# A change to a kernel

A Trainium2 kernel in Tile for eight cores. Each change is traced through the code before it is run; then its result is given, and at the end why.

## The inputs

From the reference program:

~~~python
D_MODEL = 1024
BATCH = 1
SEQ = 256
DEPTH = 1
N_META = 16
S5_GROUP = 16
S5_GROUPS = 32
S5_WIDTH = S5_GROUP * S5_GROUPS
S5_STATE = 64
DT_MIN = 0.001
DT_MAX = 0.1
HG_HEADS = 4
HG_HEAD_DIM = 128
HG_WIDTH = HG_HEADS * HG_HEAD_DIM
CHUNK = 64
N_BRANCH = 2
IN_WIDTH = S5_WIDTH + 4 * HG_WIDTH + N_BRANCH * D_MODEL
IN_SPLITS = (S5_WIDTH, S5_WIDTH + HG_WIDTH, S5_WIDTH + 2 * HG_WIDTH,
             S5_WIDTH + 3 * HG_WIDTH, S5_WIDTH + 4 * HG_WIDTH)
N_EXPERTS = 32
TOP_K = 4
D_EXPERT = D_MODEL
SWIGLU_ALPHA = 1.702
SWIGLU_LIMIT = 7.0
MOE_BLOCK = 256
EPS = 1e-6
kernel_name = "hybrid_s5_hgrn2_moe_meta"
~~~

The reference program's inputs, by name, type and shape, before any split over the cores:

~~~text
x: bfloat16 [1, 256, 1024]
meta_tokens: bfloat16 [16, 1024]
norm1_gain: bfloat16 [1, 1024]
w_in: bfloat16 [1, 1024, 4608]
s5_lambda_re: bfloat16 [1, 32, 64]
s5_lambda_im: bfloat16 [1, 32, 64]
s5_log_dt: bfloat16 [1, 32]
s5_b_re: bfloat16 [1, 32, 64, 16]
s5_b_im: bfloat16 [1, 32, 64, 16]
s5_c_re: bfloat16 [1, 32, 16, 64]
s5_c_im: bfloat16 [1, 32, 16, 64]
s5_d: bfloat16 [1, 32, 16]
s5_w_glu: bfloat16 [1, 512, 512]
hgrn_lb_logits: bfloat16 [2, 512]
hgrn_norm_gain: bfloat16 [1, 512]
w_branch_s5: bfloat16 [1, 512, 1024]
w_branch_hgrn: bfloat16 [1, 512, 1024]
w_out: bfloat16 [1, 1024, 1024]
norm2_gain: bfloat16 [1, 1024]
w_router: bfloat16 [1, 1024, 32]
b_router: bfloat16 [1, 32]
w_gate_up: bfloat16 [1, 32, 1024, 2048]
b_gate_up: bfloat16 [1, 32, 2048]
w_down: bfloat16 [1, 32, 1024, 1024]
b_down: bfloat16 [1, 32, 1024]
final_norm_gain: bfloat16 [1024]
~~~

## The kernel

This version passes the check below.

~~~python
import contextlib
import math
import numpy as np
import concourse.bass as bass
from concourse import mybir
ALL = ("core_a", "core_b", "hbm")
F32 = mybir.dt.float32
BF16 = mybir.dt.bfloat16
I32 = mybir.dt.int32
U8 = mybir.dt.uint8
AF = mybir.ActivationFunctionType
OP = mybir.AluOpType
AX = mybir.AxisListType
CAP = 64
REST = 256 - CAP
RING1 = 11
RING2 = 3
T = 272
MAGIC = 12582912.0
TWO_PI = 6.2831845
MSG2 = 130
def input_shard_spec():
    return {
        "w_gate_up": (None, ALL, None, None),
        "w_down": (None, ALL, None, None),
        "b_gate_up": (None, ALL, None),
        "b_down": (None, None, ALL),
        "s5_lambda_re": (None, ALL, None),
        "s5_lambda_im": (None, ALL, None),
        "s5_log_dt": (None, ALL),
        "s5_b_re": (None, ALL, None, None),
        "s5_b_im": (None, ALL, None, None),
        "s5_c_re": (None, ALL, None, None),
        "s5_c_im": (None, ALL, None, None),
        "s5_d": (None, ALL, None),
        "s5_w_glu": (None, None, ALL),
        "w_branch_s5": (None, None, ALL),
        "w_branch_hgrn": (None, None, ALL),
        "w_out": (None, None, ALL),
        "hgrn_norm_gain": (None, ALL),
        "final_norm_gain": (ALL,),
        "norm2_gain": (None, None),
        "w_router": (None, ALL, None),
    }
def _tables():
    p = np.arange(128)
    f = {}
    f["ident"] = np.eye(128)
    f["bmask"] = np.stack([(g == 2 * j + p // 64) for j in range(2) for g in range(4)], 1)
    f["cmaskC"] = np.stack([((p // 16) == 2 * j + g) for j in range(2) for g in range(2)], 1)
    f["cmask"] = np.stack([(p // 32 == c) for c in range(4)], 1)
    off, cols, o = {}, [], 0
    for k, v in f.items():
        off[k] = (o, o + v.shape[1])
        o += v.shape[1]
        cols.append(v.astype(np.float32))
    f32 = np.concatenate(cols, 1)
    i, j = p[None, :], p[:, None]
    u8 = ((j <= i) & (j // 32 == i // 32)).astype(np.uint8)
    ustrict = (j < i).astype(np.float32)
    return f32, off, u8, ustrict
def kernel(tc, ins, outs):
    nc = tc.nc
    out = outs[0]
    f32np, foff, u8np, usnp = _tables()
    t_f32 = nc.inline_tensor(f32np, name="tab_f32")
    t_u8 = nc.inline_tensor(u8np, name="tab_u8")
    t_us = nc.inline_tensor(usnp, name="tab_us")
    V, S, G, PE, SP = nc.vector, nc.scalar, nc.gpsimd, nc.tensor, nc.sync
    def act(out, in_, func, **kw):
        return S.activation(out, in_, func, **kw)
    def tt(out, a, b, op, eng=None):
        return (eng or V).tensor_tensor(out=out, in0=a, in1=b, op=op)
    def ts(out, a, s1, s2, op0, op1=None, eng=None):
        if op1 is None:
            return (eng or V).tensor_scalar(out=out, in0=a, scalar1=s1, scalar2=None, op0=op0)
        return (eng or V).tensor_scalar(out=out, in0=a, scalar1=s1, scalar2=s2, op0=op0, op1=op1)
    def stt(out, a, s, b, op0, op1, **kw):
        return V.scalar_tensor_tensor(out=out, in0=a, scalar=s, in1=b, op0=op0, op1=op1, **kw)
    es = contextlib.ExitStack()
    with es:
        cp = es.enter_context(tc.sbuf_pool(name="const", bufs=1))
        wp = es.enter_context(tc.sbuf_pool(name="wts", bufs=RING1))
        pp = es.enter_context(tc.psum_pool(name="ps", bufs=8))
        def ct(shape, dt, name):
            return cp.tile(shape, dt, name=name)
        def ps(shape, name, dt=F32):
            return pp.tile(shape, dt, name=name, tag="ps")
        y1all = ct([64, 8, 256], BF16, "y1all")
        p2all = ct([128, 8, 256], BF16, "p2all")
        mall = ct([128, 8, 256], BF16, "mall")
        h1all = ct([128, 8, 256], BF16, "h1all")
        lgall = ct([128, 8, 66], F32, "lgall")
        rsall = ct([128, 8, 256], BF16, "rsall")
        h2all = ct([128, 8, MSG2], F32, "h2all")
        exch = [y1all, p2all, mall, h1all, rsall, h2all, lgall]
        es.enter_context(tc.manual_schedule())
        cc = es.enter_context(
            tc.collective(
                replica_groups=[list(range(8))], shared_outs=[t[:] for t in exch], sems=7
            )
        )
        S.preload_act_table_set("exp_and_others")
        xr = ct([128, 2, 1024], BF16, "xr")
        xin = ins["x"][0].rearrange("(t p) c -> t p c", p=128)
        SP.dma_start(out=xr[:, 0], in_=xin[0])
        cf = ct([128, f32np.shape[1]], F32, "cf")
        S.dma_start(out=cf[:], in_=t_f32[:, :])
        SP.dma_start(out=xr[:, 1], in_=xin[1])
        lam_r = ct([128, 2], BF16, "lam_r")
        lam_i = ct([128, 2], BF16, "lam_i")
        ldt = ct([128, 2], BF16, "ldt")
        S.dma_start(out=lam_r[:], in_=ins["s5_lambda_re"][0].rearrange("(j g) p -> (g p) j", j=2))
        S.dma_start(out=lam_i[:], in_=ins["s5_lambda_im"][0].rearrange("(j g) p -> (g p) j", j=2))
        for g in range(2):
            src = ins["s5_log_dt"][0, g : g + 3 : 2].partition_broadcast(64)
            G.dma_start(out=ldt[64 * g : 64 * g + 64, :], in_=src)
        xm = ct([16, 1024], BF16, "xm")
        S.dma_start(out=xm[:], in_=ins["meta_tokens"][:, :])
        gq = ct([16, 128], BF16, "gq")
        S.dma_start(out=gq[0:8], in_=ins["norm1_gain"][0].rearrange("(k p) -> k p", p=128))
        S.dma_start(out=gq[8:16], in_=ins["norm2_gain"][0].rearrange("(k p) -> k p", p=128))
        pid = SP.partition_id()
        pidv = V.partition_id()
        hd = (pid // 2) * 128
        own = pid * 64
        oth = hd + 64 - (pid % 2) * 64
        tcol = ct([128, T], F32, "tcol")
        G.iota(tcol[:], pattern=[[1, T]], base=0, channel_multiplier=0, allow_small_or_imprecise_dtypes=True)
        def C(name):
            a, b = foff[name]
            return cf[:, a:b]
        esA = contextlib.ExitStack()
        sp = esA.enter_context(tc.sbuf_pool(name="work", bufs=1))
        def wt(shape, dt, name, tag=None):
            return sp.tile(shape, dt, name=name, tag=tag or name)
        wi = wt([128, 8, 768], BF16, "wi", tag="wi")
        lbl = ct([128, 2], BF16, "lbl")
        SP.dma_start(
            out=lbl[:], in_=ins["hgrn_lb_logits"][:, bass.ds(hd, 128)].rearrange("l c -> c l")
        )
        win = ins["w_in"][0].rearrange("(k p) c -> p k c", p=128)
        segs = [
            (0, own, 64),
            (64, 2048 + own, 64),
            (256, 1024 + hd, 128),
            (128, 512 + hd, 128),
            (640, 1536 + oth, 64),
            (704, 1536 + own, 64),
            (384, 2560 + pid * 128, 128),
            (512, 3584 + pid * 128, 128),
        ]
        for c0, src, n in segs:
            SP.dma_start(out=wi[:, :, c0 : c0 + n], in_=win[:, :, bass.ds(src, n)])
        br = ct([128, 2, 16], BF16, "br")
        bi = ct([128, 2, 16], BF16, "bi")
        G.dma_start(out=br[:], in_=ins["s5_b_re"][0].rearrange("(j g) p h -> (g p) j h", j=2))
        G.dma_start(out=bi[:], in_=ins["s5_b_im"][0].rearrange("(j g) p h -> (g p) j h", j=2))
        cr_ = ct([64, 64], BF16, "cr_")
        ci_ = ct([64, 64], BF16, "ci_")
        G.dma_start(out=cr_[:], in_=ins["s5_c_re"][0].rearrange("g h p -> (g h) p"))
        G.dma_start(out=ci_[:], in_=ins["s5_c_im"][0].rearrange("g h p -> (g h) p"))
        hown = ct([128, 2, 128], BF16, "hown")
        SP.dma_start(
            out=hown[:],
            in_=ins["x"][0][:, bass.ds(pid * 128, 128)].rearrange("(t p) c -> p t c", p=128),
        )
        wglu = ct([64, 8, 64], BF16, "wglu")
        SP.dma_start(out=wglu[:], in_=ins["s5_w_glu"][0].rearrange("(r p) c -> p r c", p=64))
        wb = ct([128, 8, 128], BF16, "wb")
        SP.dma_start(out=wb[0:64], in_=ins["w_branch_s5"][0].rearrange("(r p) c -> p r c", p=64))
        SP.dma_start(out=wb[64:128], in_=ins["w_branch_hgrn"][0].rearrange("(r p) c -> p r c", p=64))
        wo = ct([128, 8, 128], BF16, "wo")
        SP.dma_start(out=wo[:], in_=ins["w_out"][0].rearrange("(r p) c -> p r c", p=128))
        wr = ct([128, 32], BF16, "wr")
        g2o = ct([128, 1], BF16, "g2o")
        brt = ct([128, 32], BF16, "brt")
        bgu = ct([8, 4, 256], BF16, "bgu")
        bdn = ct([32, 128], BF16, "bdn")
        us = ct([128, 128], F32, "us")
        gfo = ct([128, 128], BF16, "gfo")
        SP.dma_start(
            out=g2o[:],
            in_=ins["norm2_gain"][0, bass.ds(pid * 128, 128)].rearrange("(c o) -> c o", o=1),
        )
        def late_loads():
            G.dma_start(out=wr[:], in_=ins["w_router"][0])
            G.dma_start(out=brt[:], in_=ins["b_router"][0].partition_broadcast(128))
            G.dma_start(out=bgu[:], in_=ins["b_gate_up"][0].rearrange("e (j r) -> j e r", j=8))
            G.dma_start(out=bdn[:], in_=ins["b_down"][0])
            G.dma_start(out=us[:], in_=t_us[:, :])
            G.dma_start(out=gfo[:], in_=ins["final_norm_gain"][:].partition_broadcast(128))
        stream, slots = [], []
        def paced(dst, src):
            d = SP.dma_start(out=dst, in_=src)
            if len(stream) >= 4:
                tc.add_manual_dep(
                    d.ins,
                    stream[-4].ins.name,
                    mybir.DependencyInfo(mybir.DependencyClass.Sync, mybir.DependencyReason.DATA),
                    reason="pace",
                )
            stream.append(d)
        def load_slot(i, pool, tag):
            e, q = divmod(i, 6)
            w = pool.tile([128, 4096], BF16, name="w", tag=tag)
            if q < 4:
                v = w[:].rearrange("p (k c) -> p k c", k=2)
                for k in range(2):
                    r = 256 * q + 128 * k
                    for h in range(2):
                        c = slice(1024 * h, 1024 * h + 1024)
                        paced(v[:, k, c], ins["w_gate_up"][0, e, r : r + 128, c])
            elif e < 3:
                v = w[:].rearrange("p (j c) -> p j c", j=4)
                for j in range(4):
                    r = 512 * (q - 4) + 128 * j
                    paced(v[:, j, :], ins["w_down"][0, e, r : r + 128, :])
            else:
                v = w[:].rearrange("p (j c) -> p j c", j=8)
                src = ins["w_down"][0, e].rearrange("(j p) c -> p j c", p=128)
                for j in range(4):
                    paced(
                        v[:, 2 * j : 2 * j + 2, :],
                        src[:, 2 * j : 2 * j + 2, 512 * (q - 4) : 512 * (q - 4) + 512],
                    )
            slots.append(v)
        for i in range(RING1):
            load_slot(i, wp, "w")
        identb = ct([128, 128], BF16, "identb")
        ones = ct([128, 128], BF16, "ones")
        eps = ct([128, 1], F32, "eps")
        rmask = ct([128, T], F32, "rmask")
        warm = ct([128, 512], BF16, "warm")
        V.memset(ones[:], 1.0)
        V.memset(warm[:], 0.0)
        V.memset(eps[:], 1e-6)
        V.memset(rmask[:], 1.0)
        V.memset(rmask[:, 0:1], 0.0)
        V.memset(rmask[:, 16:272].rearrange("p (c l) -> p c l", l=32)[:, :, 0:1], 0.0)
        ssq = ct([128, 3], F32, "ssq")
        V.memset(ssq[:], 1.0)
        mhalf = ct([128, 3], F32, "mhalf")
        mone = ct([128, 3], F32, "mone")
        V.memset(mhalf[:], -0.5)
        V.memset(mone[:], -1.0)
        V.tensor_copy(out=identb[:], in_=C("ident"))
        def warm_at(tile_, n):
            w = tile_[:].rearrange("p a b -> p (a b)")
            for _ in range(n):
                PE.matmul(w, ones[:], warm[:], start=True, stop=True)
        def warm_pe(n):
            w_ps = ps([128, 512], "w_ps")
            for _ in range(n):
                PE.matmul(w_ps[:], ones[:], warm[:], start=True, stop=True)
        warm_pe(12)
        junk = wt([128, 1024], BF16, "junk", tag="x2b")
        junk2 = wt([128, 1024], BF16, "junk2", tag="x2a")
        s_ = {}
        def sm(name, n=2):
            s_[name] = wt([128, n], F32, "s5_" + name)
            return s_[name][:]
        lr, li = lam_r[:], lam_i[:]
        dt, x_, th, e_, tx = sm("dt"), sm("x"), sm("th"), sm("e"), sm("tx")
        tu, nn, tri, trs = sm("tu"), sm("nn"), sm("tri", 6), sm("trs", 6)
        tur = tri[:, 0:2]
        sinw, cosw, shw = trs[:, 0:2], trs[:, 2:4], trs[:, 4:6]
        r1 = ct([128, 3], F32, "r1")
        act(junk[:], xr[:, 0], AF.Square, accum_out=ssq[:, 0:1])
        act(dt, ldt[:], AF.Exp)
        act(junk[0:16], xm[:], AF.Square, accum_out=ssq[0:16, 2:3])
        stt(junk2[:], xr[:, 1], 1.0, xr[:, 1], OP.mult, OP.mult, accum_out=ssq[:, 1:2])
        m_, m2, rec, lrr, lii = sm("m"), sm("m2"), sm("rec"), sm("lrr"), sm("lii")
        lam_ops = [
            lambda: tt(m_, lr, lr, OP.mult),
            lambda: tt(m2, li, li, OP.mult),
            lambda: tt(m_, m_, m2, OP.add),
            lambda: V.reciprocal(out=rec, in_=m_),
            lambda: tt(lrr, lr, rec, OP.mult),
            lambda: tt(lii, li, rec, OP.mult),
        ]
        tri_ops = [
            lambda: tt(x_, lr, dt, OP.mult),
            lambda: tt(th, li, dt, OP.mult),
            lambda: ts(tu, th, 1.0 / (2 * math.pi), None, OP.mult),
            lambda: ts(nn, tu, MAGIC, MAGIC, OP.add, OP.subtract),
            lambda: tt(tur, tu, nn, OP.subtract),
            lambda: ts(tri[:, 4:6], tur, 0.5, None, OP.mult),
            lambda: ts(nn, tur, 0.25, MAGIC, OP.add, OP.add),
            lambda: ts(nn, nn, MAGIC, None, OP.subtract),
            lambda: stt(tri[:, 2:4], tur, 0.25, nn, OP.add, OP.subtract),
        ]
        for i in range(len(tri_ops)):
            for ops in (tri_ops, lam_ops):
                if i < len(ops):
                    ops[i]()
        ts(r1[:], ssq[:], 1.0 / 1024, 1e-6, OP.mult, OP.add, eng=G)
        tt(r1[:], r1[:], mhalf[:, 0:3], OP.pow, eng=G)
        act(e_, x_, AF.Exp)
        act(tx, x_, AF.Tanh, scale=0.5)
        act(trs, tri, AF.Sin, scale=TWO_PI)
        gt_ps = ps([128, 16], "gt_ps", BF16)
        PE.transpose(gt_ps[:], gq[:], identb[0:16, 0:16])
        g12 = ct([128, 16], F32, "g12")
        V.tensor_copy(out=g12[:], in_=gt_ps[:])
        xn = wt([128, 2, 1024], BF16, "xn", tag="x4")
        xnm = wt([16, 1024], BF16, "xnm", tag="x2a")
        ts(xn[:, 0], xr[:, 0], r1[:, 0:1], None, OP.mult)
        ts(xn[:, 1], xr[:, 1], r1[:, 1:2], None, OP.mult)
        ts(xnm[:], xm[:], r1[0:16, 2:3], None, OP.mult)
        ph = wt([128, 4, T], F32, "ph", tag="bigA")
        pn = wt([128, 4, T], F32, "pn", tag="bigB")
        em1 = sm("em1")
        ts(em1, e_, 1.0, None, OP.add, eng=G)
        tt(em1, em1, tx, OP.mult, eng=G)
        rr = sm("rr")
        ts(rr, em1, 1.0, None, OP.add, eng=G)
        nr = sm("nr")
        tt(nr, em1, cosw, OP.mult, eng=G)
        sh2 = sm("sh2")
        tt(sh2, shw, shw, OP.mult, eng=G)
        ts(sh2, sh2, -2.0, None, OP.mult, eng=G)
        tt(nr, sh2, nr, OP.add, eng=G)
        ni = sm("ni")
        tt(ni, rr, sinw, OP.mult, eng=G)
        a1, a2, cre, cim = sm("a1"), sm("a2"), sm("cre"), sm("cim")
        a3, a4 = sm("a3"), sm("a4")
        tt(a1, nr, lrr, OP.mult, eng=G)
        tt(a2, ni, lii, OP.mult, eng=G)
        tt(a3, ni, lrr, OP.mult, eng=G)
        tt(a4, nr, lii, OP.mult, eng=G)
        tt(cre, a1, a2, OP.add, eng=G)
        tt(cim, a3, a4, OP.subtract, eng=G)
        bbr = wt([128, 2, 16], F32, "bbr")
        bbi = wt([128, 2, 16], F32, "bbi")
        tmpb = wt([128, 2, 16], F32, "tmpb")
        tmpc = wt([128, 2, 16], F32, "tmpc")
        def b16(a):
            return a.unsqueeze(2).to_broadcast([128, 2, 16])
        tt(tmpb[:], bi[:], b16(cim), OP.mult, eng=G)
        tt(bbr[:], br[:], b16(cre), OP.mult, eng=G)
        tt(bbr[:], bbr[:], tmpb[:], OP.subtract, eng=G)
        tt(tmpc[:], br[:], b16(cim), OP.mult, eng=G)
        tt(bbi[:], bi[:], b16(cre), OP.mult, eng=G)
        tt(bbi[:], bbi[:], tmpc[:], OP.add, eng=G)
        bd = wt([128, 2, 2, 64], BF16, "bd")
        bm = C("bmask").rearrange("p (j g) -> p j g", j=2)
        for j in range(2):
            for c, src in enumerate((bbr, bbi)):
                tt(
                    bd[:, j, c, :].rearrange("p (g h) -> p g h", g=4),
                    src[:, j, :].unsqueeze(1).to_broadcast([128, 4, 16]),
                    bm[:, j, :].unsqueeze(2).to_broadcast([128, 4, 16]),
                    OP.mult,
                    eng=G,
                )
        dsk = ct([64, 1], BF16, "dsk")
        G.dma_start(out=dsk[:], in_=ins["s5_d"][0].rearrange("g (h o) -> (g h) o", o=1))
        hgain = ct([128, 1], BF16, "hgain")
        G.dma_start(out=hgain[64:128, :], in_=ins["hgrn_norm_gain"][0].rearrange("(c o) -> c o", o=1))
        am = ct([128, 128], U8, "am")
        G.dma_start(out=am[:], in_=t_u8[:, :])
        cx = wt([64, 2, 4, 64], BF16, "cx")
        for c, src in enumerate((cr_, ci_)):
            tt(
                cx[:, c],
                src[:].unsqueeze(1).to_broadcast([64, 4, 64]),
                C("cmaskC")[0:64].unsqueeze(2).to_broadcast([64, 4, 64]),
                OP.mult,
                eng=G,
            )
        asb = wt([128, 2, 128], BF16, "asb")
        G.memset(asb[:], 0.0)
        xg = wt([128, 8, T], BF16, "xg")
        tps = []
        for i, (n, lo) in enumerate(((128, 16), (128, 144), (16, 0))):
            tp = ps([128, 8, n], "tp", BF16)
            for k in range(8):
                if n == 128:
                    PE.transpose(tp[:, k, :], xn[:, i, 128 * k : 128 * k + 128], identb[:])
                else:
                    PE.transpose(tp[:, k, :], xnm[:, 128 * k : 128 * k + 128], identb[0:16, 0:16])
            tps.append(tp)
        g1b = g12[:, 0:8].unsqueeze(2)
        for i, lo in ((0, 16), (1, 144)):
            for k in range(3):
                act(xg[:, k, lo : lo + 128], tps[i][:, k, :], AF.Copy, scale=g12[:, k : k + 1])
            tt(
                xg[:, 3:8, lo : lo + 128], tps[i][:, 3:8],
                g1b[:, 3:8].to_broadcast([128, 5, 128]), OP.mult,
            )
        tt(xg[:, 3:8, 0:16], tps[2][:, 3:8], g1b[:, 3:8].to_broadcast([128, 5, 16]), OP.mult)
        tt(xg[:, 0:3, 0:16], tps[2][:, 0:3], g1b[:, 0:3].to_broadcast([128, 3, 16]), OP.mult)
        for j in range(2):
            ts(ph[:, j, :], tcol[:], tur[:, j : j + 1], None, OP.mult)
            ts(ph[:, 2 + j, :], tcol[:], tur[:, j : j + 1], 0.25, OP.mult, OP.add)
        ts(pn[:], ph[:], MAGIC, MAGIC, OP.add, OP.subtract)
        tt(ph[:], ph[:], pn[:], OP.subtract)
        def proj(c0, m, lo, name, p=None):
            p = p if p is not None else ps([m, T - lo], name)[:]
            for k in range(8):
                PE.matmul(p, wi[:, k, c0 : c0 + m], xg[:, k, lo:T], start=(k == 0), stop=(k == 7))
            return p
        uo = proj(0, 128, 0, "uo")
        uT = wt([64, T], BF16, "uT")
        S.copy(out=uT[:], in_=uo[0:64, :])
        tab = wt([128, 4, T], F32, "tab")
        act(tab[:], ph[:], AF.Sin, scale=TWO_PI)
        S.preload_act_table_set("exp_and_others")
        tabb = wt([128, 4, 256], BF16, "tabb")
        lbt = ct([128, 5], F32, "lbt")
        tt(lbt[:, 0:1], lbl[:, 0:1], lbl[:, 1:2], OP.subtract)
        act(lbt[:, 1:2], lbt[:, 0:1], AF.Tanh, scale=0.5)
        bt_ps = ps([64, 4, 128], "bt_ps", BF16)
        for j in range(2):
            for c in range(2):
                PE.transpose(bt_ps[:, 2 * j + c, :], bd[:, j, c, :], identb[:])
        bt = wt([64, 4, 128], BF16, "bt")
        V.tensor_copy(out=bt[:], in_=bt_ps[:])
        bu = []
        for i in range(4):
            b = ps([128, T], "bu")
            PE.matmul(b[:], bt[:, i, :], uT[:], start=True, stop=True)
            bu.append(b)
        W = [wt([128, 4, T], F32, "W0", tag="bigA"), wt([128, 4, T], F32, "W1", tag="bigB")]
        for j in range(2):
            cj, sj = tab[:, 2 + j, :], tab[:, j, :]
            tt(W[j][:, 0], bu[2 * j][:], cj, OP.mult)
            tt(W[j][:, 1], bu[2 * j + 1][:], sj, OP.mult)
            tt(W[j][:, 0], W[j][:, 0], W[j][:, 1], OP.add, eng=G)
            tt(W[j][:, 2], bu[2 * j + 1][:], cj, OP.mult)
            tt(W[j][:, 3], bu[2 * j][:], sj, OP.mult)
            tt(W[j][:, 2], W[j][:, 2], W[j][:, 3], OP.subtract, eng=G)
        G.tensor_copy(out=tabb[:], in_=tab[:, :, 16:])
        f_ps = proj(256, 128, 0, "f_ps")
        thf = wt([128, T], F32, "thf")
        act(thf[:], f_ps, AF.Tanh, scale=0.5)
        tho = wt([128, 256], F32, "tho")
        act(tho[64:128], uo[64:128, 16:], AF.Tanh, scale=0.5)
        sgo = wt([128, 256], F32, "sgo")
        q_ps = proj(128, 128, 16, "q_ps")
        qT = wt([128, 256], F32, "qT")
        thq = wt([128, 256], F32, "thq")
        act(thq[:], q_ps, AF.Tanh, scale=0.5)
        ts(lbt[:, 2:3], lbt[:, 1:2], -0.25, 0.25, OP.mult, OP.add)
        ts(lbt[:, 3:4], lbt[:, 2:3], -1.0, 1.0, OP.mult, OP.add)
        ts(lbt[:, 4:5], lbt[:, 2:3], -1.0, None, OP.mult)
        fT = wt([128, T], F32, "fT")[:]
        kT = wt([128, T], F32, "kT")[:]
        ts(fT, thf[:], lbt[:, 2:3], lbt[:, 3:4], OP.mult, OP.add)
        ts(kT, thf[:], lbt[:, 4:5], lbt[:, 2:3], OP.mult, OP.add, eng=G)
        stt(sgo[64:128], tho[64:128], 1.0, uo[64:128, 16:], OP.add, OP.mult)
        stt(qT[:], thq[:], 1.0, q_ps, OP.add, OP.mult)
        zz = [wt([128, 2, T], BF16, "zz0"), wt([128, 2, T], BF16, "zz1")]
        for j in range(2):
            rb = rr[:, j : j + 1].to_broadcast([128, T])
            for c in range(2):
                V.tensor_tensor_scan(
                    out=zz[j][:, c], data0=rb, data1=W[j][:, 2 * c], initial=0.0, op0=OP.mult, op1=OP.add
                )
        v_ps = ps([128, 3, 128], "v_ps")
        for i, (n, lo) in enumerate(((128, 16), (128, 144), (16, 0))):
            for k in range(8):
                PE.matmul(
                    v_ps[0:n, i, :], xg[:, k, lo : lo + n], wi[:, k, 640:768],
                    start=(k == 0), stop=(k == 7),
                )
        vn = wt([128, 3, 128], BF16, "vn")
        S.copy(out=vn[:, 0:2], in_=v_ps[:, 0:2])
        S.copy(out=vn[0:16, 2], in_=v_ps[0:16, 2])
        g_ps = ps([128, 2, 256], "g_ps")
        for i in range(2):
            proj(384 + 128 * i, 128, 16, "g", g_ps[:, i, :])
        ct_ps = ps([128, 4, 64], "ct_ps", BF16)
        for c in range(2):
            for j in range(2):
                PE.transpose(
                    ct_ps[:, 2 * c + j, :],
                    cx[:, c, 2 * j : 2 * j + 2, :].rearrange("p a b -> p (a b)"),
                    identb[0:64, 0:64],
                )
        ctr = wt([128, 2, 64], BF16, "ctr")
        nct = wt([128, 4, 64], BF16, "nct")
        S.copy(out=ctr[:], in_=ct_ps[:, 0:2, :])
        S.mul(nct[:], ct_ps[:], -1.0)
        gth = wt([128, 2, 256], F32, "gth")
        act(gth[:], g_ps[:], AF.Tanh, scale=0.5)
        hgt = wt([128, 9, T], F32, "hgt", tag="wi")
        lf, bT, e1, e2, exq, exk, exb, ro = (hgt[:, i, :] for i in range(8))
        S.preload_act_table_set("natural_log_exp_and_others")
        act(lf, fT, AF.Ln)
        late_loads()
        pr = [wt([128, 4, 256], BF16, "pr0"), wt([128, 4, 256], BF16, "pr1")]
        y_ps = ps([64, 256], "y_ps")
        n = 0
        for j in range(2):
            cj, sj = tabb[:, 2 + j, :], tabb[:, j, :]
            zr, zi = zz[j][:, 0, 16:], zz[j][:, 1, 16:]
            tt(pr[j][:, 0], zr, cj, OP.mult)
            tt(pr[j][:, 1], zi, sj, OP.mult)
            tt(pr[j][:, 2], zr, sj, OP.mult)
            tt(pr[j][:, 3], zi, cj, OP.mult)
            for q, w in enumerate((ctr[:, j], nct[:, j], nct[:, 2 + j], nct[:, 2 + j])):
                PE.matmul(y_ps[:], w, pr[j][:, q, :], start=(n == 0), stop=(n == 7))
                n += 1
        xo_ps = ps([128, 2, 128], "xo_ps", BF16)
        for t in range(2):
            PE.transpose(xo_ps[:, t, :], hown[:, t, :], identb[:])
        xoT = ct([128, 256], BF16, "xoT")
        S.copy(out=xoT[:].rearrange("p (t c) -> p t c", t=2), in_=xo_ps[:])
        wrf = ct([128, 32], F32, "wrf")
        tt(wrf[:], wr[:], g2o[:].to_broadcast([128, 32]), OP.mult)
        usb = ct([128, 128], BF16, "usb")
        V.tensor_copy(out=usb[:], in_=us[:])
        bone = ct([8, 8, CAP], BF16, "bone")
        V.tensor_copy(out=bone[:], in_=identb[0:8, 0:8].unsqueeze(2).to_broadcast([8, 8, CAP]))
        warm_pe(16)
        vb = wt([128, 2, 4, 128], BF16, "vb", tag="x4")
        for t in range(2):
            tt(
                vb[:, t],
                vn[:, t, :].unsqueeze(1).to_broadcast([128, 4, 128]),
                C("cmask").unsqueeze(2).to_broadcast([128, 4, 128]),
                OP.mult,
                eng=G,
            )
        V.tensor_tensor_scan(out=bT, data0=rmask[:], data1=lf, initial=0.0, op0=OP.mult, op1=OP.add)
        b3 = bT[:, 16:].rearrange("p (c l) -> p c l", l=32)
        e13 = e1[:, 0:256].rearrange("p (c l) -> p c l", l=32)
        tt(e13, b3, b3[:, :, 15:16].to_broadcast([128, 8, 32]), OP.subtract)
        ts(e1[:, 0:256], e1[:, 0:256], 80.0, -80.0, OP.min, OP.max)
        tt(
            e2[:, 16:].rearrange("p (c l) -> p c l", l=32),
            b3[:, :, 31:32].to_broadcast([128, 8, 32]), b3, OP.subtract, eng=G,
        )
        tt(e2[:, 0:16], bT[:, 15:16].to_broadcast([128, 16]), bT[:, 0:16], OP.subtract, eng=G)
        act(exq[:, 0:256], e1[:, 0:256], AF.Exp)
        act(exk[:, 0:256], e1[:, 0:256], AF.Exp, scale=-1.0)
        yf = wt([64, 256], F32, "yf")
        yc = wt([64, 256], F32, "yc")
        y3 = wt([64, 256], F32, "y3")
        stt(yf[:], uT[:, 16:], dsk[:], y_ps[:], OP.mult, OP.add)
        ts(yc[:], yf[:], -7.4, None, OP.max)
        tt(y3[:], yc[:], yc[:], OP.mult)
        ts(y3[:], y3[:], 0.044715, 1.0, OP.mult, OP.add)
        tt(y3[:], y3[:], yc[:], OP.mult)
        act(y3[:], y3[:], AF.Exp, scale=-2.0 * math.sqrt(2.0 / math.pi))
        act(y3[:], y3[:], AF.Ln, bias=1.0)
        act(y3[:], y3[:], AF.Exp, scale=-1.0)
        act(e2, e2, AF.Exp)
        act(exb[:, 0:256], bT[:, 16:], AF.Exp)
        qd = wt([128, 256], BF16, "qd")
        kd = wt([128, 256], BF16, "kd")
        qi = wt([128, 256], BF16, "qi")
        ko = wt([128, T], BF16, "ko")
        tt(qd[:], qT[:], exq[:, 0:256], OP.mult)
        tt(kd[:], kT[:, 16:], exk[:, 0:256], OP.mult)
        p1 = wt([64, 256], BF16, "p1")
        tt(p1[:], yf[:], y3[:], OP.mult)
        tt(ko[:], kT, e2, OP.mult)
        cc.remote_dma_broadcast_einops(y1all[:], p1[:], remote_sem=cc.sems[0], repeat="R p f -> S p R f")
        cc.wait_inc(cc.sems[0], 16, acquire=[y1all[:]])
        tt(qi[:], qT[:], exb[:, 0:256], OP.mult, eng=G)
        a_ps = ps([128, 2, 128], "a_ps")
        for t in range(2):
            sl = slice(128 * t, 128 * t + 128)
            PE.matmul(a_ps[:, t], kd[:, sl], qd[:, sl], start=True, stop=True)
        kot_ps = ps([128, 3, 128], "kot_ps", BF16)
        PE.transpose(kot_ps[:, 0, :], ko[:, 16:144], identb[:])
        PE.transpose(kot_ps[:, 1, :], ko[:, 144:272], identb[:])
        PE.transpose(kot_ps[0:16, 2, :], ko[:, 0:16], identb[:])
        kot = wt([128, 3, 128], BF16, "kot")
        S.copy(out=kot[0:16, 2, :], in_=kot_ps[0:16, 2, :])
        S.copy(out=kot[:, 0:2, :], in_=kot_ps[:, 0:2, :])
        for t in range(2):
            V.copy_predicated(out=asb[:, t, :], mask=am[:], data=a_ps[:, t])
        kvm = ps([128, 128], "kvm")
        PE.matmul(kvm[:], kot[0:16, 2, :], vn[0:16, 2, :], start=True, stop=True)
        kvs = []
        for t in range(2):
            kv = ps([128, 4, 128], "kv")
            PE.matmul(
                kv[:].rearrange("p c e -> p (c e)"), kot[:, t, :],
                vb[:, t].rearrange("p c e -> p (c e)"), start=True, stop=True,
            )
            kvs.append(kv)
        st = wt([128, 8, 128], F32, "st", tag="bigA")
        sb = wt([128, 8, 128], BF16, "sb", tag="x2b")
        V.tensor_copy(out=st[:, 0], in_=kvm[:])
        exb3 = exb[:, 0:256].rearrange("p (c l) -> p c l", l=32)
        o_ps = ps([128, 256], "o_ps")
        for t in range(2):
            PE.matmul(
                o_ps[:, 128 * t : 128 * t + 128], vn[:, t, :], asb[:, t, :],
                start=(t == 0), stop=False, skip_group_check=True,
            )
        z_ps = ps([64, 256], "z_ps")
        zc = wt([64, 256], F32, "zc")
        def step(c):
            stt(st[:, c + 1], st[:, c], exb3[:, c, 31:32], kvs[c // 4][:, c % 4], OP.mult, OP.add)
        def inter(c):
            S.copy(out=sb[:, c], in_=st[:, c] if c else kvm[:])
            PE.matmul(
                o_ps[:, 32 * c : 32 * c + 32], sb[:, c], qi[:, 32 * c : 32 * c + 32],
                start=False, stop=(c == 7), skip_group_check=True,
            )
        for c in range(5):
            step(c)
            warm_pe(1)
            inter(c)
        for r in range(8):
            PE.matmul(z_ps[:], wglu[:, r, :], y1all[:, r, :], start=(r == 0), stop=(r == 7))
        for c in range(5, 8):
            if c < 7:
                step(c)
            inter(c)
        osq = wt([128, 256], BF16, "osq")
        act(osq[:], o_ps[:], AF.Square)
        os_ps = ps([128, 256], "os_ps")
        PE.matmul(os_ps[:], ones[:], osq[:], start=True, stop=True)
        p2 = wt([128, 256], BF16, "p2")
        ts(zc[:], z_ps[:], -43.0, None, OP.max)
        act(zc[:], zc[:], AF.Exp, scale=-1.0)
        act(zc[:], zc[:], AF.Ln, bias=1.0)
        act(zc[:], zc[:], AF.Exp, scale=-1.0)
        act(ro[64:128, 0:256], os_ps[64:128], AF.Ln, scale=0.25 / 128, bias=eps[64:128])
        act(ro[64:128, 0:256], ro[64:128, 0:256], AF.Exp, scale=-0.5)
        tt(p2[0:64], zc[:], p1[:], OP.mult)
        hg4 = ct([128, 1], F32, "hg4")
        ts(hg4[64:128], hgain[64:128], 0.25, None, OP.mult)
        tt(sgo[64:128], sgo[64:128], o_ps[64:128], OP.mult)
        stt(p2[64:128], sgo[64:128], hg4[64:128], ro[64:128, 0:256], OP.mult, OP.mult)
        cc.remote_dma_broadcast_einops(p2all[:], p2[:], remote_sem=cc.sems[1], repeat="R p f -> S p R f")
        cc.wait_inc(cc.sems[1], 16, acquire=[p2all[:]])
        warm_pe(12)
        bs_ps = ps([128, 256], "bs_ps")
        bh_ps = ps([128, 256], "bh_ps")
        for r in range(8):
            PE.matmul(bs_ps[:], wb[0:64, r, :], p2all[0:64, r, :], start=(r == 0), stop=(r == 7))
        for r in range(8):
            PE.matmul(bh_ps[:], wb[64:128, r, :], p2all[64:128, r, :], start=(r == 0), stop=(r == 7))
        mg = wt([128, 256], BF16, "mg")
        stt(gth[:, 0], gth[:, 0], 1.0, bs_ps[:], OP.add, OP.mult)
        stt(gth[:, 1], gth[:, 1], 1.0, bh_ps[:], OP.add, OP.mult)
        tt(mg[:], gth[:, 0], gth[:, 1], OP.add)
        cc.remote_dma_broadcast_einops(mall[:], mg[:], remote_sem=cc.sems[2], repeat="R p f -> S p R f")
        cc.wait_inc(cc.sems[2], 16, acquire=[mall[:]])
        esA.close()
        sp = es.enter_context(tc.sbuf_pool(name="work2", bufs=1, reuse_waits="tile"))
        wp2 = es.enter_context(tc.sbuf_pool(name="wts2", bufs=RING2, reuse_waits="tile"))
        for i in range(RING1, RING1 + RING2):
            load_slot(i, wp2, "w2")
        for i in range(RING1 + RING2, 24):
            load_slot(i, wp, "w")
        warm_pe(12)
        dt_ps = ps([128, 256], "dt_ps")
        for r in range(8):
            PE.matmul(dt_ps[:], wo[:, r, :], mall[:, r, :], start=(r == 0), stop=(r == 7))
        h1T = wt([128, 256], F32, "h1T")
        stt(h1T[:], dt_ps[:], 0.5, xoT[:], OP.mult, OP.add)
        hsq = wt([128, 256], BF16, "hsq")
        act(hsq[:], h1T[:], AF.Square)
        lg_ps = ps([128, 2, 33], "lg_ps")
        for t in range(2):
            sl = slice(128 * t, 128 * t + 128)
            PE.matmul(lg_ps[:, t, 0:32], h1T[:, sl], wrf[:], start=True, stop=True)
            PE.matmul(lg_ps[:, t, 32:33], hsq[:, sl], ones[:, 0:1], start=True, stop=True)
        dh_ps = ps([128, 2, 128], "dh_ps")
        for t in range(2):
            for r in range(8):
                PE.matmul(
                    dh_ps[:, t, :], mall[:, r, 128 * t : 128 * t + 128], wo[:, r, :],
                    start=(r == 0), stop=(r == 7),
                )
        lgm = wt([128, 66], F32, "lgm")
        V.tensor_copy(out=lgm[:], in_=lg_ps[:].rearrange("p t c -> p (t c)"))
        cc.remote_dma_broadcast_einops(lgall[:], lgm[:], remote_sem=cc.sems[6], repeat="R p f -> S p R f")
        h1o = wt([128, 256], BF16, "h1o")
        stt(
            h1o[:], dh_ps[:].rearrange("p t c -> p (t c)"), 0.5,
            hown[:].rearrange("p t c -> p (t c)"), OP.mult, OP.add,
        )
        cc.remote_dma_broadcast_einops(h1all[:], h1o[:], remote_sem=cc.sems[3], repeat="R p f -> S p R f")
        cc.wait_inc(cc.sems[6], 16, acquire=[lgall[:]])
        cc.wait_inc(cc.sems[3], 16, acquire=[h1all[:]])
        warm_pe(16)
        lgs = wt([128, 2, 33], F32, "lgs")
        V.tensor_reduce(
            out=lgs[:].rearrange("p t c -> p (t c)"),
            in_=lgall[:].rearrange("p r x -> p x r"),
            axis=AX.X, op=OP.add,
        )
        r2 = wt([128, 2], F32, "r2")
        act(r2[:].unsqueeze(2), lgs[:, :, 32:33], AF.Ln, scale=1.0 / 1024, bias=eps[:])
        act(r2[:], r2[:], AF.Exp, scale=-0.5)
        lg = wt([128, 2, 32], F32, "lg")
        m8 = wt([128, 2, 8], F32, "m8")
        negm = wt([128, 2], F32, "negm")
        den = wt([128, 2], F32, "den")
        msk = wt([128, 2, 32], F32, "msk")
        wts = wt([128, 2, 32], F32, "wts")
        mskl = wt([128, 2, 4], F32, "mskl")
        mskb = wt([128, 2, 4], BF16, "mskb")
        own4 = bass.ds(pidv * 4, 4)
        for t in range(2):
            stt(lg[:, t, :], lgs[:, t, 0:32], r2[:, t : t + 1], brt[:], OP.mult, OP.add)
            V.max(out=m8[:, t, :], in_=lg[:, t, :])
        tt(msk[:], lg[:], m8[:, :, 3:4].to_broadcast([128, 2, 32]), OP.is_ge)
        V.tensor_copy(out=mskl[:], in_=msk[:, :, own4])
        V.tensor_copy(out=mskb[:], in_=mskl[:])
        rk_ps = ps([128, 2, 4], "rk_ps")
        PE.matmul(rk_ps[:, 0, :], usb[:], mskb[:, 0, :], start=True, stop=True)
        PE.matmul(rk_ps[:, 1, :], usb[:], mskb[:, 1, :], start=True, stop=False)
        PE.matmul(rk_ps[:, 1, :], ones[:], mskb[:, 0, :], start=False, stop=True)
        ts(negm[:].unsqueeze(2), m8[:, :, 0:1], -1.0, None, OP.mult)
        for t in range(2):
            act(wts[:, t, :], lg[:, t, :], AF.Exp, bias=negm[:, t : t + 1])
        rk = wt([128, 2, 4], F32, "rk")
        stt(rk[:], rk_ps[:], 1.0, mskl[:], OP.add, OP.mult)
        ts(rk[:], rk[:], -1.0, None, OP.add)
        sel = wt([128, 2, 4, CAP], BF16, "sel")
        selw = wt([128, 2, 4, CAP], BF16, "selw")
        iota = tcol[:, 0:CAP]
        warm_pe(4)
        sel0 = wt([128, 2, 4, CAP], BF16, "sel0")
        for t in range(2):
            tt(
                sel0[:, t], iota.unsqueeze(1).to_broadcast([128, 4, CAP]),
                rk[:, t, :].unsqueeze(2).to_broadcast([128, 4, CAP]), OP.is_equal,
            )
            ts(sel[:, t], sel0[:, t], r2[:, t : t + 1], None, OP.mult)
        S.preload_act_table_set("exp_and_others")
        xe = wt([128, 8, 4, CAP], BF16, "xe")
        h13 = h1all[:].rearrange("p r (t c) -> p r t c", t=2)
        for k in range(8):
            x_ps = ps([128, 4 * CAP], "x_ps")
            for t in range(2):
                rhs = sel[:, t].rearrange("p e c -> p (e c)")
                PE.matmul(x_ps[:], h13[:, k, t, :], rhs, start=(t == 0), stop=(t == 1))
            dst = xe[:, k].rearrange("p e c -> p (e c)")
            if k % 2:
                act(dst, x_ps[:], AF.Copy, scale=g12[:, 8 + k : 9 + k])
            else:
                ts(dst, x_ps[:], g12[:, 8 + k : 9 + k], None, OP.mult)
        ct_ps2 = ps([128, 4], "ct_ps2")
        for t in range(2):
            PE.matmul(ct_ps2[:], ones[:], mskb[:, t, :], start=(t == 0), stop=(t == 1))
        mxf = wt([128, 1], F32, "mxf")
        mxi = wt([128, 1], I32, "mxi")
        V.tensor_reduce(out=mxf[:], in_=ct_ps2[:], axis=AX.X, op=OP.max)
        V.tensor_copy(out=mxi[:], in_=mxf[:])
        rden = wt([128, 2], F32, "rden")
        for t in range(2):
            stt(
                wts[:, t, :], wts[:, t, :], 1.0, msk[:, t, :], OP.mult, OP.mult,
                accum_out=den[:, t : t + 1],
            )
        V.reciprocal(out=rden[:], in_=den[:])
        wtb = wt([128, 2, 32], BF16, "wtb")
        tt(wts[:], wts[:], rden[:].unsqueeze(2).to_broadcast([128, 2, 32]), OP.mult)
        V.tensor_copy(out=wtb[:], in_=wts[:])
        wlh = wt([128, 2, 4], F32, "wlh")
        ts(wlh[:], wts[:, :, own4], 0.5, None, OP.mult)
        for t in range(2):
            tt(
                selw[:, t], sel0[:, t], wlh[:, t, :].unsqueeze(2).to_broadcast([128, 4, CAP]),
                OP.mult, eng=G,
            )
        cw = wt([128, 2, 2, 128], BF16, "cw")
        wlT = wt([32, 2, 128], BF16, "wlT")
        accs = {}
        yes = [wt([128, 1024], BF16, f"ye{q}") for q in range(2)]
        def combine_setup():
            cw_ps = ps([128, 2, 2, 128], "cw_ps", BF16)
            for q in range(2):
                for t in range(2):
                    PE.transpose(
                        cw_ps[:, q, t, :],
                        selw[:, t, 2 * q : 2 * q + 2, :].rearrange("p e c -> p (e c)"), identb[:],
                    )
            S.copy(out=cw[:], in_=cw_ps[:])
            wl_ps = ps([32, 2, 128], "wl_ps", BF16)
            for t in range(2):
                PE.transpose(wl_ps[:, t, :], wtb[:, t, :], identb[:])
            V.tensor_copy(out=wlT[:], in_=wl_ps[:])
        def gate_up(e, middle):
            g = ps([128, 8, CAP], "g")
            u = ps([128, 8, CAP], "u")
            for q, dst in enumerate((g, u)):
                PE.matmul(
                    dst[:].rearrange("p j c -> p (j c)"),
                    bgu[:, e, :].rearrange("p (r two) -> p two r", two=2)[:, q, :],
                    bone[:].rearrange("p j c -> p (j c)"),
                    start=True, stop=False, skip_group_check=True,
                )
            for k in range(8):
                if k in middle:
                    middle[k]()
                w = slots[6 * e + k // 2][:, k % 2, :].rearrange("p (c two) -> p two c", two=2)
                for j in range(8):
                    for q, dst in enumerate((g, u)):
                        PE.matmul(
                            dst[:, j, :], w[:, q, 128 * j : 128 * j + 128], xe[:, k, e, :],
                            start=False, stop=(k == 7), skip_group_check=True,
                        )
            ga = sp.tile([128, 8, CAP], F32, name="ga")
            up = sp.tile([128, 8, CAP], F32, name="up")
            th_ = sp.tile([128, 8, CAP], F32, name="th_")
            hd_ = sp.tile([128, 8, CAP], BF16, name="hd_", bufs=2)
            S.copy(out=up[:], in_=u[:])
            ts(ga[:], g[:], 7.0, None, OP.min)
            act(th_[:], ga[:], AF.Tanh, scale=0.851)
            ts(up[:], up[:], 7.0, -7.0, OP.min, OP.max)
            stt(th_[:], th_[:], 1.0, ga[:], OP.add, OP.mult)
            stt(hd_[:], up[:], 1.0, th_[:], OP.add, OP.mult)
            return hd_
        ex = wt([128, 2, 1024], BF16, "ex")
        G.memset(ex[:], 0.0)
        def overflow(fb, cpt):
            groups = [(a, min(128, REST - a)) for a in range(0, REST, 128)]
            s0 = wt([128, 2, REST], BF16, "s0")
            sl2 = wt([128, 2, REST], BF16, "sl2")
            cw2 = wt([128, 2, 2, 128], BF16, "cw2")
            xe2 = p2all[:, :, 0:REST]
            hd2 = wt([128, 8, REST], BF16, "hd2")
            ga2 = wt([128, REST], F32, "ga2")
            up2 = wt([128, REST], F32, "up2")
            th2 = wt([128, REST], F32, "th2")
            ye2 = wt([128, 2, 256], BF16, "ye2")
            wq = mall[:]
            rke = wt([128, 2, 2], F32, "rke")
            bge = wt([8, 256], BF16, "bge")
            with tc.For_i(0, 4, 1) as e:
                V.tensor_copy(out=rke[:, :, 0:1], in_=rk[:, :, bass.ds(e, 1)])
                V.tensor_copy(out=rke[:, :, 1:2], in_=wlh[:, :, bass.ds(e, 1)])
                V.tensor_copy(out=bge[:].unsqueeze(1), in_=bgu[:, bass.ds(e, 1), :])
                cps = cpt[:, 0:4, :].rearrange("p (q t) c -> p q t c", q=2)
                for t in range(2):
                    ts(s0[:, t], tcol[:, CAP:256], rke[:, t, 0:1], None, OP.is_equal)
                    ts(sl2[:, t], s0[:, t], r2[:, t : t + 1], None, OP.mult)
                    ts(s0[:, t], s0[:, t], rke[:, t, 1:2], None, OP.mult)
                    for q, (a, n) in enumerate(groups):
                        PE.transpose(cps[0:n, q, t, :], s0[:, t, a : a + n], identb[:])
                for q, (a, n) in enumerate(groups):
                    V.tensor_copy(out=cw2[0:n, q], in_=cps[0:n, q])
                for k in range(8):
                    xp = fb[:, 0:REST]
                    for t in range(2):
                        PE.matmul(xp, h13[:, k, t, :], sl2[:, t], start=(t == 0), stop=(t == 1))
                    ts(xe2[:, k], xp, g12[:, 8 + k : 9 + k], None, OP.mult)
                for j in range(8):
                    G.dma_start(
                        out=wq,
                        in_=ins["w_gate_up"][0, bass.ds(e, 1), :, 256 * j : 256 * j + 256].rearrange(
                            "o (k p) c -> p (o k) c", p=128
                        ),
                    )
                    gu2 = [fb[:, 0:REST], fb[:, REST : 2 * REST]]
                    for q, dst in enumerate(gu2):
                        for k in range(8):
                            w = wq[:, k, :].rearrange("p (c two) -> p two c", two=2)[:, q, :]
                            PE.matmul(dst, w, xe2[:, k, :], start=(k == 0), stop=False)
                        PE.matmul(
                            dst,
                            bge[:].rearrange("p (r two) -> p two r", two=2)[:, q, :],
                            bone[:, j, 0:1].to_broadcast([8, REST]),
                            start=False, stop=True,
                        )
                    ts(ga2[:], gu2[0], 7.0, None, OP.min)
                    act(th2[:], ga2[:], AF.Tanh, scale=0.851)
                    ts(up2[:], gu2[1], 7.0, -7.0, OP.min, OP.max)
                    stt(th2[:], th2[:], 1.0, ga2[:], OP.add, OP.mult)
                    stt(hd2[:, j], up2[:], 1.0, th2[:], OP.add, OP.mult)
                for hf in range(4):
                    sl = slice(256 * hf, 256 * hf + 256)
                    G.dma_start(out=wq, in_=ins["w_down"][0, bass.ds(e, 1), :, sl].rearrange("o (j p) c -> p (o j) c", p=128))
                    for q, (a, n) in enumerate(groups):
                        y2 = fb[:, 0:256]
                        for j in range(8):
                            PE.matmul(
                                y2[0:n], hd2[:, j, a : a + n], wq[:, j, :], start=(j == 0), stop=(j == 7)
                            )
                        V.tensor_copy(out=ye2[0:n, q], in_=y2[0:n])
                    for t in range(2):
                        c2 = fb[:, 0:256]
                        for q, (a, n) in enumerate(groups):
                            PE.matmul(
                                c2, cw2[0:n, q, t, :], ye2[0:n, q],
                                start=(q == 0), stop=(q == len(groups) - 1),
                            )
                        tt(ex[:, t, sl], ex[:, t, sl], c2, OP.add)
        def combine(lo, hi, q, ye, hf, first, last):
            sl = slice(512 * hf, 512 * hf + 512)
            for t in range(2):
                if first:
                    accs[2 * t + hf] = ps([128, 512], "acc")
                PE.matmul(
                    accs[2 * t + hf][:], cw[lo:hi, q, t, :], ye[lo:hi, sl],
                    start=first, stop=last, skip_group_check=True,
                )
        class Down:
            def __init__(self, e, hd_):
                self.e, self.hd = e, hd_
            def mm(self):
                yT = self.yT = ps([128, 8, CAP], "yT")
                for j in range(8):
                    w = slots[6 * self.e + 4 + j // 4][:, j % 4, :]
                    for m in range(8):
                        PE.matmul(
                            yT[:, m, :], w[:, 128 * m : 128 * m + 128], self.hd[:, j, :],
                            start=(j == 0 and m == 0), stop=(j == 7), skip_group_check=True,
                        )
                self.ys = sp.tile([128, 8, CAP], BF16, name="ys")
                V.tensor_copy(out=self.ys[:, 0:4], in_=yT[:, 0:4])
                S.copy(out=self.ys[:, 4:8], in_=yT[:, 4:8])
            def tr(self):
                lo = CAP * (self.e % 2)
                ty = self.ty = ps([128, 8, 128], "ty", BF16)
                for m in range(8):
                    PE.transpose(ty[lo : lo + CAP, m, :], self.ys[:, m, :], identb[:])
                yv = yes[self.e // 2][lo : lo + CAP].rearrange("p (m c) -> p m c", m=8)
                V.tensor_copy(out=yv[:, 0:4], in_=ty[lo : lo + CAP, 0:4])
                S.copy(out=yv[:, 4:8], in_=ty[lo : lo + CAP, 4:8])
        def down_last(hd_):
            ye = yes[1]
            for hf in range(2):
                y = ps([128, 512], "y_p")
                for j in range(8):
                    PE.matmul(
                        y[CAP:128], hd_[:, j, :], slots[22 + hf][:, j, :], start=(j == 0), stop=(j == 7)
                    )
                sl = slice(512 * hf, 512 * hf + 512)
                for t in range(2):
                    PE.matmul(
                        accs[2 * t + hf][:], identb[:], ex[:, t, sl],
                        start=False, stop=False, skip_group_check=True,
                    )
                (V.tensor_copy if hf else S.copy)(out=ye[CAP:128, sl], in_=y[CAP:128])
                combine(CAP, 128, 1, ye, hf, False, True)
        D = [Down(0, gate_up(0, {}))]
        D.append(Down(1, gate_up(1, {1: combine_setup, 4: D[0].mm})))
        D[0].tr()
        D.append(Down(2, gate_up(2, {4: D[1].mm})))
        D[1].tr()
        def comb01():
            for hf in range(2):
                combine(0, 128, 0, yes[0], hf, True, False)
        D.append(Down(3, gate_up(3, {2: comb01, 4: D[2].mm})))
        D[2].tr()
        load = nc.values_load(mxi[0:1, 0:1], min_val=0, max_val=256)
        with tc.If(load > CAP, preferred_fallthrough_block=False):
            overflow(D[2].yT[:].rearrange("p a b -> p (a b)"), D[2].ty)
        S.preload_act_table_set("natural_log_exp_and_others")
        for hf in range(2):
            combine(0, CAP, 1, yes[1], hf, False, False)
        warm_at(D[2].yT, 8)
        down_last(D[3].hd)
        part = wt([128, 8, 2, 128], BF16, "part")
        for hf in range(2):
            for t in range(2):
                dst = part[:, 4 * hf : 4 * hf + 4, t, :]
                src = accs[2 * t + hf][:].rearrange("p (r c) -> p r c", r=4)
                (V.tensor_copy if t else S.copy)(out=dst, in_=src)
        cc.remote_dma_broadcast_einops(
            rsall[:], part[:].rearrange("p s t c -> p s (t c)"), remote_sem=cc.sems[4],
            rearrange="R p S f -> S p R f",
        )
        cc.wait_inc(cc.sems[4], 16, acquire=[rsall[:]])
        warm_pe(8)
        r_ps = ps([128, 256], "r_ps")
        PE.matmul(r_ps[:], identb[:], h1o[:], start=True, stop=False, skip_group_check=True)
        for t in range(2):
            PE.matmul(
                r_ps[:, 128 * t : 128 * t + 128], wlT[:, t, :], bdn[:],
                start=False, stop=False, skip_group_check=True,
            )
        for r in range(8):
            PE.matmul(r_ps[:], identb[:], rsall[:, r, :], start=False, stop=(r == 7), skip_group_check=True)
        ms2 = wt([128, MSG2], F32, "ms2")
        jk = wt([128, 128], BF16, "jk")
        for t in range(2):
            act(
                jk[:], r_ps[:, 128 * t : 128 * t + 128], AF.Square,
                accum_out=ms2[:, 128 + t : 129 + t],
            )
        tt(
            ms2[:, 0:128].bitcast(BF16).rearrange("p (t c) -> p t c", t=2),
            r_ps[:].rearrange("p (t c) -> p t c", t=2),
            gfo[:].unsqueeze(1).to_broadcast([128, 2, 128]),
            OP.mult,
        )
        cc.remote_dma_broadcast_einops(h2all[:], ms2[:], remote_sem=cc.sems[5], repeat="R p f -> S p R f")
        cc.wait_inc(cc.sems[5], 16, acquire=[h2all[:]])
        ss3 = wt([128, 2], F32, "ss3")
        r3 = wt([128, 2], F32, "r3")
        V.tensor_reduce(
            out=ss3[:], in_=h2all[:, :, 128:MSG2].rearrange("p r x -> p x r"),
            axis=AX.X, op=OP.add,
        )
        act(r3[:], ss3[:], AF.Ln, scale=1.0 / 1024, bias=eps[:])
        act(r3[:], r3[:], AF.Exp, scale=-0.5)
        ot = wt([128, 2, 1024], BF16, "ot")
        for t in range(2):
            ts(
                ot[:, t, :].rearrange("p (r c) -> p r c", r=8),
                h2all[:, :, 0:128].bitcast(BF16)[:, :, 128 * t : 128 * t + 128], r3[:, t : t + 1], None, OP.mult,
            )
            SP.dma_start(out=out[0, 128 * t : 128 * t + 128, :], in_=ot[:, t, :])
~~~

## The check

Each version is built for the chip and then run in the instruction-level simulator with its race detector on. The run must end, and the outputs must be finite and agree with the reference within bounds. A version can fail by a data race, a semaphore race, a deadlock, NaN or inf, wrong values, a read of memory that it has not written, or a refusal by the build. The simulator fills memory that was never written with NaN and refuses most reads of bytes that still belong to an earlier tile. Tile gives a tile its slot at its first write; tiles of one tag take their slots in the order in which the code first writes them, while other ready work may be reordered; a deadlock over slots is found when the kernel is built.

## Change 1, to the kernel above

~~~diff
--- before.py
+++ after.py
@@ -12,7 +12,8 @@
 OP = mybir.AluOpType
 AX = mybir.AxisListType
 CAP = 64
-REST = 256 - CAP
+LIM = 24
+REST = 256 - LIM
 RING1 = 11
 RING2 = 3
 T = 272
@@ -722,6 +723,10 @@
         selw = wt([128, 2, 4, CAP], BF16, "selw")
         iota = tcol[:, 0:CAP]
         warm_pe(4)
+        lim = wt([128, CAP], F32, 'lim')
+        G.iota(lim[:], pattern=[[1, CAP]], base=0, channel_multiplier=0, allow_small_or_imprecise_dtypes=True)
+        G.memset(lim[:, LIM:CAP], -7.0)
+        iota = lim[:]
         sel0 = wt([128, 2, 4, CAP], BF16, "sel0")
         for t in range(2):
             tt(
@@ -836,7 +841,7 @@
                 V.tensor_copy(out=bge[:].unsqueeze(1), in_=bgu[:, bass.ds(e, 1), :])
                 cps = cpt[:, 0:4, :].rearrange("p (q t) c -> p q t c", q=2)
                 for t in range(2):
-                    ts(s0[:, t], tcol[:, CAP:256], rke[:, t, 0:1], None, OP.is_equal)
+                    ts(s0[:, t], tcol[:, LIM:256], rke[:, t, 0:1], None, OP.is_equal)
                     ts(sl2[:, t], s0[:, t], r2[:, t : t + 1], None, OP.mult)
                     ts(s0[:, t], s0[:, t], rke[:, t, 1:2], None, OP.mult)
                     for q, (a, n) in enumerate(groups):
@@ -948,7 +953,7 @@
         D.append(Down(3, gate_up(3, {2: comb01, 4: D[2].mm})))
         D[2].tr()
         load = nc.values_load(mxi[0:1, 0:1], min_val=0, max_val=256)
-        with tc.If(load > CAP, preferred_fallthrough_block=False):
+        with tc.If(load > LIM, preferred_fallthrough_block=False):
             overflow(D[2].yT[:].rearrange("p a b -> p (a b)"), D[2].ty)
         S.preload_act_table_set("natural_log_exp_and_others")
         for hf in range(2):
~~~

### Trace

1. The diff, in order.
   - `LIM = 24; REST = 256 - LIM`: REST goes from 192 to 232. `groups`, `s0`, `sl2`, `hd2`, `ga2`, `up2`, `th2`, `xe2` and the slices of `fb` follow it.
   - A new tile `lim` [128, 64] F32 (tag `lim`, pool `work2`) is filled by a GpSimd iota and a memset of columns 24:64. The name `iota` is rebound to it.
   - The `s0` compare reads `tcol[:, LIM:256]`.
   - The branch tests `load > LIM`.

2. Selection values. `ts(rk[:], rk[:], -1.0, None, OP.add)` leaves -1 for an unselected token and its rank 0..255 otherwise. Columns 0..23 of `lim` hold 0..23, and columns 24..63 hold -7. Rank 0 hits column 0, rank 23 hits column 23, and rank 24 hits none; -1 never equals -7. In the overflow, `tcol[:, 24:256]` has 232 columns with values 24..255, so rank 24 lands in column 0 and rank 255 in column 231. Every rank is served exactly once.

3. Is `lim` written before it is read, on a legal engine? Iota, then memset, both on `nc.gpsimd` into SBUF; `tt(sel0[:, t], iota...)` reads on VectorE. The Trainium skill warns that program order alone does not order the Q7 cores across partitions. Here both instructions cover partitions 0..127 at the same tile, so each core overwrites only its own 16 partitions, and Tile, which tracks the tile, makes the memset wait for the iota. The read by VectorE crosses engines and is tracked through the tile. Closed.

4. Do the wider PSUM slices stay in the bank? `fb` is `yT`, 8*64 = 512 fp32 = 2 KiB. `gu2` takes 0:232 and 232:464, which is below 512. The second group's `start` clears bits over the bank but keeps the data, and the first group has already ended. `y2` and `c2` use 0:256. `cps` is bf16 [128, 4, 128] in `ty`, with n = 128 and n = 104. The last group is `(128, 104)`, and `cw2[0:n, q]` and `ye2[0:n, q]` have 128 partitions. `xe2 = p2all[:, :, 0:232]` fits 256 columns. No index leaves its tile.

5. Does SBUF hold the growth? Per partition, `s0` and `sl2` gain 160 B each, `hd2` 640, `ga2`/`up2`/`th2` 160 each, and `lim` 256: 1,696 B in all. With `RING1 = 11` and `RING2 = 3` filling memory, the sum must be made. Small tiles are rounded up to 32 B.

6. Pool `const`.
   - Exchange tiles: five of 4,096, plus 2,112 and 4,160 = 26,752.
   - `xr` 4,096, `cf` 576, three lambda/dt tiles 96, `xm` 2,048, `gq` 256, `tcol` 1,088, `lbl` 32, `br`/`bi` 128, `cr_`/`ci_` 256, `hown` 512, `wglu` 1,024, `wb` 2,048, `wo` 2,048: running 40,960.
   - `wr`, `g2o`, `brt` 160, `bgu` 2,048, `bdn` 256, `us` 512, `gfo` 256, `identb` and `ones` 512, `eps` 32, `rmask` 1,088, `warm` 1,024: 46,848.
   - `ssq`, `mhalf`, `mone`, `r1` 128, `g12` 64, `dsk`/`hgain` 64, `am` 128, `lbt` 32, `xoT` 512, `wrf` 128, `usb` 256, `bone` 1,024, `hg4` 32: 49,216.

7. Rings: 11 * 8,192 = 90,112 and 3 * 8,192 = 24,576. With `const` that makes 163,904. The pool `work` is closed by `esA.close()` before `work2` opens.

8. Pool `work2` after the change, `bufs=1` with one tag per name.
   - `h1T` through `lgs` 2,624; `r2` through `rk` 1,024; `sel`, `selw`, `sel0` 3,072; `lim` 256; `xe` 4,096: 11,072.
   - `mxf`, `mxi`, `rden`, `wtb`, `wlh` 256; `cw` 1,024; `wlT` 512; `ye0`/`ye1` 4,096; `ga`, `up`, `th_` 6,144; two `hd_` 2,048; `ex` 4,096: 29,248.
   - `s0`/`sl2` 1,856; `cw2` 1,024; `hd2` 3,712; `ga2`/`up2`/`th2` 2,784; `ye2` 1,024; `rke`, `bge` 544: 40,192.
   - `ys` 1,024; `part` 4,096; `ms2` 544; `jk` 256; `ss3`/`r3` 64; `ot` 4,096: 50,272.

9. Total: 163,904 + 50,272 = 214,176 B. The Trainium skill's SBUF page gives 224 KiB active minus 16 KiB of descriptor scratch, about 208 KiB = 212,992 B. The excess is 1,184 B. Before the change the same sum is 212,480, which fits with 512 B free. Would unrounded small tiles rescue it? Rounding accounts for 350 B in `const` and 304 in `work2`; without it the total is 213,522, still over. The overflow tiles allocated from `sp` have their own tags, so these share nothing.

10. Weighing: ranks, banks and ordering all hold, so the arithmetic of the change is sound. The one fault is space in `work2`, met while the kernel is built and independent of schedule. The forecast is a refusal for lack of SBUF; the remaining doubt is the exact usable size, which the page gives as approximate.

Verdict before the run: the build refuses it (chance of passing: 14 in 100).

### Result

The version was refused by the build.

~~~text
ValueError: Not enough space for pool "wts2" with 24 kb per partition, max_allocated=0 in MemoryType.SB. There was 22.6875 kb per partition left
Pool allocated at kernel.py:719
~~~

## Trying a fix

Step 9 of the trace found this fault. The ring `wts2` wants its 24 kb and 22.6875 kb remain, so the shortfall is 1,344 B where step 9 had 1,184. Widening `REST` and adding `lim` caused it; `hd2` can lie in `xe`, which is dead by then.

~~~diff
--- before.py
+++ after.py
@@ -828,5 +828,5 @@
             cw2 = wt([128, 2, 2, 128], BF16, "cw2")
             xe2 = p2all[:, :, 0:REST]
-            hd2 = wt([128, 8, REST], BF16, "hd2")
+            hd2 = xe[:].rearrange("p k e c -> p k (e c)")[:, :, 0:REST]
             ga2 = wt([128, REST], F32, "ga2")
             up2 = wt([128, REST], F32, "up2")
~~~

Dropping the 3,712 B of `hd2` covers 1,344 B and leaves 2,368 B. The view has 8 rows of 256 columns, enough for 232, and the last read of `xe`, in `gate_up(3, ...)`, precedes the branch; Tile tracks that reuse. The main risk left is the overflow branch itself: with an average load of 32 per expert it now runs, and its ordering or values could show a fault so far hidden. Chance of passing: 82 in 100.

The patched version passed the check.

The patched version passed, which confirms that `hd2` as a view of `xe` cures the shortage with the whole change kept; it was not run on a chip. What it gives up is separate storage: writes to `hd2` wait for the last reads of `xe`. The pass covers the overflow branch: 256 tokens with at least 4 experts each over 32 experts give some expert a load of at least 32, above `LIM`, so at least one core takes it. Another place to save is `ga2`, `up2` and `th2`, which could lie in `ga`, `up` and `th_`; no run tested that.

## Why change 1 failed

The deciding rule comes from the message: a pool must fit in what the pools already open leave, so `wts2` is refused although `work2` is the pool that grew.

The change adds 1,696 B to `work2`, while `const` and `wts` are unchanged. Before it, 1,696 − 1,344 = 352 B were free after `wts2`, so that pool fitted.

On a chip. The build refuses this version, so no program exists and nothing reaches a chip.

The trace in hindsight. The forecast was right. Steps 6 to 9, which add up the pools, decided it; 49,216, 163,904, 50,272 and 214,176 B hold for the listed tiles.

Step 9 is false in "The excess is 1,184 B" and "fits with 512 B free": the message gives 24,576 − 23,232 = 1,344 B short, hence 352 B free before. The 160 B gap is not explained by printed lines; likely it is the usable limit, given as approximate, or a reservation not listed. Step 10's "space in `work2`" names the pool that grew; the refused one is `wts2`.

The refused build could not test steps 2 to 4. The patched version's pass agrees with them, and no second fault showed.

To carry over. When a widened constant or a new tile enlarges a pool in a kernel whose weight rings nearly fill SBUF, add up every pool open at that point in bytes and compare the growth with the slack left for the next pool.
